# A change to a kernel

A Trainium2 kernel in raw Bass. Each change is traced through the code before it is run; then its result is given, and at the end why.

## The inputs

From the reference program:

~~~python
D_MODEL = 1024
BATCH = 1
SEQ = 256
DEPTH = 4
N_MIXERS = 3
HEAD_DIM = 64
N_HEADS = D_MODEL // HEAD_DIM
MIX_WIDTH = N_HEADS * HEAD_DIM
ROT_DIM = HEAD_DIM // 4
ROPE_THETA = 500000.0
Q_BLOCK = 128
IDX_HEADS = 8
IDX_DIM = 64
IDX_ROT = IDX_DIM // 4
TOPK_MAX = 256
DSA_BLOCK = 32
FOX_HEADS = N_HEADS
MLA_HEADS = N_HEADS
MLA_NOPE = 64
MLA_ROPE = 32
MLA_V = 64
Q_LORA = 384
KV_LORA = 256
D_FF = 2816
ALPHA = (2.0 * DEPTH) ** 0.25
BETA = (8.0 * DEPTH) ** -0.25
LN_EPS = 1e-5
RMS_EPS = 1e-6
N_DSA = (DEPTH + 2) // 3
N_FOX = (DEPTH + 1) // 3
N_MLA = DEPTH // 3
DSA_IN = 3 * MIX_WIDTH + IDX_HEADS * IDX_DIM + IDX_DIM + IDX_HEADS
FOX_IN = 3 * MIX_WIDTH + FOX_HEADS
MLA_IN = Q_LORA + KV_LORA + MLA_ROPE
DEPTH_2 = 1
ATTN_SCALE = HEAD_DIM ** -0.5
SWA_HEADS = 8
SWA_KV_HEADS = 2
SWA_WINDOW = 128
SWA_Q = SWA_HEADS * HEAD_DIM
SWA_KV = SWA_KV_HEADS * HEAD_DIM
SSM_WIDTH = 512
SSM_GROUP = 16
SSM_GROUPS = SSM_WIDTH // SSM_GROUP
SSM_STATE = 64
DT_MIN = 0.001
def setup_inputs(seed=0):
    out = dict(first_inputs(seed))
    for name, value in second_inputs(seed + 1).items():
        if name != "x":
            out[name + "_2"] = value
    return out
def setup_inputs(seed=0):
    import zlib
    import numpy as np
    out = dict(_drawn_inputs(seed))
    spreads = {}
    factors = {'mla_q_norm_g': 8.0,
     'mla_kv_norm_g': 8.0,
     'norm_mix_2': 5.933,
     'sinks_2': 44.072,
     'lam_re_2': 64.0,
     'lam_im_2': 37.856,
     'log_step_2': 39.736,
     'b_re_2': 54.056,
     'b_im_2': 53.712,
     'c_re_2': 54.224,
     'c_im_2': 53.064,
     'norm_ffn_2': 8.699,
     'norm_final_2': 7.992}
    for name, (base, spread) in spreads.items():
        noise = np.random.default_rng([zlib.crc32(name.encode()), seed]).standard_normal(out[name].shape)
        drawn = base * np.exp(spread * noise) if base else spread * noise
        out[name] = __import__('jax').numpy.asarray(drawn.astype(out[name].dtype))
    for name, factor in factors.items():
        out[name] = (out[name] * factor).astype(out[name].dtype)
    return out
~~~

## The kernel

This version passes the check below. Parts that the changes do not touch are left out, as marked.

~~~python
from contextlib import ExitStack
import numpy as np
import concourse.bass as bass
from concourse import mybir
F32 = mybir.dt.float32
F32R = mybir.dt.float32r
ALU = mybir.AluOpType
ACT = mybir.ActivationFunctionType
AX_X = mybir.AxisListType.X
P = 128
S = 256
NT = S // P
DM = 1024
KT = DM // P
# ... lines 15 to 22 left out
SLOTS = 5
# ... lines 24 to 62 left out
NORMED = dict(var_ready=2, rstd_ready=2, nmr_ready=2, xn_act=2, xn_dve=2)
TURNED = dict(t_done=4, xt_dve=4, xt_act=4, xh_ready=4, xl_ready=4, cx_ready=4)
MADE = {
    "init": TURNED,
    "norm": NORMED | TURNED,
    "final": NORMED,
    "ffn": dict(h0_done=FIT, silu_done=2 * FIT, g_made=2 * FIT, gt_done=FIT, gh_ready=FIT, gl_ready=FIT, y0_done=1, y_half=2),
# ... lines 70 to 83 left out
def stages_plan():
    plan = [dict(kind="init", c=2 * ALPHA)]
    for layer in range(DEPTH):
        mix = ("dsa", "fox", "mla", "dsa")[layer]
        plan.append(dict(kind="ffn", w=0, layer=layer, units=3 * FIT))
        plan.append(dict(kind="norm", g=3 * layer, eps=4 * LN_EPS, c=ALPHA))
# ... lines 90 to 97 left out
        plan.append(dict(kind="attn", mix=mix, layer=layer, j=layer // 3, units=units))
        plan.append(dict(kind="oproj", layer=layer, units=4))
        plan.append(dict(kind="norm", g=3 * layer + 1, eps=LN_EPS, c=2 * ALPHA))
        plan.append(dict(kind="ffn", w=1, layer=layer, units=3 * FIT))
        if layer < DEPTH - 1:
            plan.append(dict(kind="norm", g=3 * layer + 2, eps=4 * LN_EPS, c=2 * ALPHA))
    plan += [
        dict(kind="norm", g=12, eps=RMS_EPS, rms=True, lift=4 * LN_EPS),
        dict(kind="attn", mix="col", units=6),
        dict(kind="ssm_in", units=2),
        dict(kind="ssm", units=15),
        dict(kind="glu", units=2),
        dict(kind="branches", units=3),
        dict(kind="oproj2", units=4),
        dict(kind="norm", g=13, eps=RMS_EPS, rms=True),
        dict(kind="ff", units=2 * FK),
        dict(kind="final", eps=RMS_EPS, rms=True),
    ]
    unit, base = 0, {name: n for names in CREDITS.values() for name, n in names.items()}
    for n, st in enumerate(plan):
        st.setdefault("units", 0)
        st["u"] = unit
        st["base"] = dict(base)
        st["prev"] = plan[n - 1] if n else None
        st["next"] = plan[n + 1] if n + 1 < len(plan) else None
        unit += st["units"]
# ... lines 124 to 129 stand in the diff
            mla, col = st["mix"] == "mla", st["mix"] == "col"
            fills = (2 if mla else 1.5) * NH // 2
            made.update(x_filled0=int(fills), x_filled1=int(fills), x_moved0=int(fills), x_moved1=int(fills))
            made.update(qk_moved=3 * NG if mla else 8, v_moved=2 if col else 2 * NG if mla else NG)
            if st["mix"] in ("dsa", "mla"):
                made["rope_done"] = NG
        for k, n in made.items():
# ... lines 137 to 139 left out
def ring(plan, parts):
    start = {st["kind"]: st["u"] for st in plan}
    sines = next(st["u"] for st in plan if st["kind"] == "ffn" and st["layer"] == DEPTH - 1 and st["w"] == 1)
    free, held, turns = list(range(SLOTS)), {}, {}
    slot, before, nth, ahead = [], [], [], []
# ... lines 145 to 161 left out
    back = next(u for u in range(start["oproj2"], len(parts)) if slot[u] == MIXED)
# ... lines 163 to 168 left out
def filler_begin(n):
    return next(i for i in range(-1, 16) if filler_chunks(i) > 4 * n)
# ... lines 171 to 175 left out
        self.eng, self.sem, self.n = eng, sem, 0
# ... lines 177 to 184 left out
def build(nc, a, out, plan, n_units):
    T = tables()
    with ExitStack() as ctx:
# ... lines 188 to 190 left out
        def sem(name):
            if name not in sems:
                sems[name] = ctx.enter_context(nc.semaphore(name))
            return sems[name]
# ... lines 195 to 202 left out
        xT = sb("xT", [P, KT, S])
        xh = sb("xh", [P, KT, S], F32R)
        xl = sb("xl", [P, KT, S], F32R)
# ... lines 206 to 225 left out
        bias = sb("bias", [P, 3 * P])
# ... lines 227 to 235 left out
        gains = sb("gains", [P, P])
        shifts = sb("shifts", [P, P])
# ... lines 238 to 258 left out
        kr = sb("kr", [P, NT, RP])
        zf = gt[:, 0, 0:3 * NT * NH].rearrange("p (n t h) -> p n t h", n=3, t=NT)
        m8z = gt[:, 1, 0:3 * NT * NH].rearrange("p (n t h) -> p n t h", n=3, t=NT)
        ps = ctx.enter_context(nc.psum_tensor("ps", [P, 8, 512], F32))
        y = ps[:, 0:4, :].rearrange("p (t n) c -> p t n c", t=NT)
# ... lines 264 to 272 stand in the diff
            bank = ((5, 6), (7, 4))[t][k // 3]
            return ps[:, bank, (k % 3) * P:(k % 3 + 1) * P]
        def by_half(t):
            return qk_tm[:, 0:1024].rearrange("p (m t c) -> p t m c", m=2, t=NT)[:, t]
        def s_flat(t):
# ... lines 278 to 301 left out
        def qk_slot(st, i, k=0):
# ... lines 303 to 326 left out
        def cosT(j):
            o = (xn[:, :, :].rearrange("p t c -> p (t c)") if j < 8 else xT[:, :, :].rearrange("p k s -> p (k s)"))
# ... lines 329 to 357 left out
        def split_lo(dve, v):
            for u in range(split_to["lo"], min(v + 1, n_units)):
                w = widths[u]
                dve.wait_ge(sem("hi_ready"), u + 1)
                dve.tensor_tensor(lo(u)[:, 0:w], raw[:, (slot[u] + 1) % SLOTS, 0:w], hi(u)[:, 0:w].bitcast(F32),
                                  ALU.subtract).then_inc(sem("lo_ready"), 1)
            split_to["lo"] = max(split_to["lo"], v + 1)
        def split_lo_half(dve, u, h):
            assert split_to["lo"] == u
            w = widths[u] // 2
            c = slice(h * w, (h + 1) * w)
            dve.wait_ge(sem("hi_ready"), u + 1)
            last = dve.tensor_tensor(lo(u)[:, c], raw[:, (slot[u] + 1) % SLOTS, c], hi(u)[:, c].bitcast(F32), ALU.subtract)
# ... lines 371 to 376 left out
        def sources(st):
            kind, L = st["kind"], st.get("layer")
            out_ = []
            if kind == "ffn":
# ... lines 381 to 452 left out
        slot, before, nth, ahead, sines_u, mixed_u, held_u = ring(plan, [0 if u == 0 else src.shape[2] if len(src.shape) == 4 else 1
                                                                       for u, src in enumerate(units)])
# ... lines 455 to 476 left out
            return pe.matmul(o, al, bh, start=False, stop=stop, skip_group_check=True)
        def feature_major(pe, o, u, c0, kts, width, h=None, l=None, ks=None):
            h, l = (xh, xl) if h is None else (h, l)
            for k in (range(kts) if ks is None else ks):
# ... lines 481 to 489 stand in the diff
                low()
                for i, k in enumerate(ks):
                    c = i * width + c0
                    last = pe.matmul(o, xl[:, k0 + k, t * P:(t + 1) * P], hi(u)[:, c:c + n], start=False,
                                     stop=final and i == len(ks) - 1, skip_group_check=True)
                return last
            for i, k in enumerate(ks):
                if only is not None and i != only:
                    continue
                c = i * width + c0
                last = mm3(pe, o, xh[:, k0 + k, t * P:(t + 1) * P], xl[:, k0 + k, t * P:(t + 1) * P],
                           hi(u)[:, c:c + n], lo(u)[:, c:c + n], first and i == 0, final and i == len(ks) - 1)
            return last
        def down(pe, u, src, k0, t, c, ns=range(2)):
            for n in ns:
                c0 = c * DM + n * 512
                last = mm3(pe, y[:, t, n, :], src[0][:, k0 + c, t * P:(t + 1) * P], src[1][:, k0 + c, t * P:(t + 1) * P],
                           hi(u)[:, c0:c0 + 512], lo(u)[:, c0:c0 + 512], False, False)
# ... lines 508 to 513 left out
        def residual(pe, cx_ready, t, ks=range(KT)):
            pe.wait_ge(sem("cx_ready"), cx_ready + 2 * t - 2)
            for k in ks:
# ... lines 517 to 525 left out
        def _(sp):
# ... lines 527 to 530 left out
            first = raw[:, (slot[0] + 1) % SLOTS, :].rearrange("p (k h c) -> p k h c", k=4, h=2)
            for k in range(4):
                sp.dma_start(first[:, k], units[0][:, k]).then_inc(sem(f"first{k}"), 16)
# ... lines 534 to 565 left out
            for t in range(NT):
                for n in range(2):
                    c = slice(512 * n, 512 * n + 512)
# ... lines 569 to 572 left out
        def _(pool):
            def rope(buf, off, half, table, A, H, n):
# ... lines 575 to 584 left out
                pool.tensor_tensor(x1, tmp[0], tmp[1], ALU.subtract)
# ... lines 586 to 592 left out
            for st in plan:
# ... lines 594 to 601 left out
                if kind == "ffn" and u == 0:
                    pool.wait_ge(sem("consts"), N_CONSTS)
                if kind in ("norm", "final", "init") and "lift" not in st:
                    for t in range(NT):
                        if kind != "init":
                            pool.wait_ge(sem("var_ready"), b("var_ready", 0) + t + 1)
# ... lines 608 to 614 stand in the diff
                    n = st["j"]
                    pool.wait_ge(sem("ix_moved"), 2 * n + 2)
                    pool.wait_ge(sem("ix_kw"), n + 1)
                    rope(qk_tm[:, 0:1024].rearrange("p (a h d) -> p a h d", a=4, h=4), 0, 8, rope_p, 4, 4, ropes)
                    kid = qk_tm[:, 1024:1280].rearrange("p (t h d) -> p t h d", t=NT, h=2)
# ... lines 620 to 622 left out
                if kind == "ffn" and st["u"] == sines_u:
# ... lines 624 to 641 left out
                if kind == "ssm":
                    pc = Chain(pool, sem("ssm_pool"))
                    for n in range(15):
# ... lines 645 to 653 left out
                        pool.tensor_tensor(h[:, 0, :], pa[:, 0, :], pb[:, 1, :], ALU.subtract)
# ... lines 655 to 665 left out
                if kind == "attn":
# ... lines 667 to 674 left out
                    def scale(g):
# ... lines 676 to 680 left out
                    for i in range(NP):
                        scale(2 * i)
                        scale(2 * i + 1)
# ... lines 684 to 692 left out
        def _(act):
# ... lines 694 to 696 left out
            act.activation(esk[:, 0, :], mhalf[:, :], ACT.Identity)
            def steps(part):
# ... lines 699 to 704 left out
                if part == 2:
# ... lines 706 to 709 left out
                    act.activation(prm[:, CO, :], prm[:, T0, :], ACT.Sin, scale=-1.0, bias=halfpi[:, :]).then_inc(sem("prm_act"), 1)
            for st in plan:
                kind, B, u, prev = st["kind"], st["base"], st["u"], st["prev"]
                b = B.get
                def normal(t):
                    act.wait_ge(sem("nmr_ready"), b("nmr_ready", 0) + t + 1)
                    act.activation(xn[:, t, 0:512], y[:, t, 0, :], ACT.Identity, bias=nmr[:, t:t + 1],
                                   scale=rstd[:, t, 0:1]).then_inc(sem("xn_act"), 1)
                def turned(t):
                    tok = slice(t * P, (t + 1) * P)
                    for h in range(2):
                        m = 2 * t + h
                        if kind == "init" and m == 1:
                            for n in range(4):
                                act.wait_ge(sem(f"first{n}"), 16)
                                act.activation(hi(0)[:, 512 * n:512 * n + 512], raw[:, (slot[0] + 1) % SLOTS, 512 * n:512 * n + 512],
# ... lines 726 to 731 stand in the diff
                                last = act.activation(xT[:, k, tok], tb(st, t, k), ACT.Copy)
                            else:
                                last = act.activation(xT[:, k, tok], tb(st, t, k), ACT.Identity,
                                                      bias=0.0 if "rms" in st else shifts[:, g:g + 1], scale=gains[:, g:g + 1])
                        last.then_inc(sem("xt_act"), 1)
                        act.wait_ge(sem("xt_dve"), b("xt_dve", 0) + m + 1)
                        act.wait_ge(sem("xt_act"), b("xt_act", 0) + m + 1)
                        act.activation(xh[:, 4 * h:4 * h + 4, tok], xT[:, 4 * h:4 * h + 4, tok], ACT.Copy).then_inc(sem("xh_ready"), 1)
                if kind == "init":
# ... lines 741 to 743 left out
                    for h in range(2):
                        c = slice(1024 * h, 1024 * h + 1024)
# ... lines 746 to 748 left out
                if "lift" in st:
                    split_hi(act, u + 1)
                    for t in range(NT):
                        act.wait_ge(sem("lift_made"), 2 * t + 2)
                        act.activation(xT[:, :, t * P:(t + 1) * P], xn[:, t, :].rearrange("p (k s) -> p k s", k=KT), ACT.Square,
                                       accum_out=sm[:, t, 0:1]).then_inc(sem("lift_sum"), 1)
                        act.wait_ge(sem("rstd_ready"), b("rstd_ready") + 2 * t + 2)
                        act.activation(lifted(t, 0), xn[:, t, 0:512], ACT.Identity, scale=rstd[:, t, 1:2]).then_inc(sem("xn_act"), 1)
                        turned(t)
                        split_hi(act, u + 2)
                elif kind == "norm":
# ... lines 760 to 765 left out
                    if st["next"]["kind"] in ("latent", "index", "forget"):
# ... lines 767 to 771 left out
                if kind == "ffn":
# ... lines 773 to 800 left out
                if kind == "index":
# ... lines 802 to 812 left out
                    for h in range(8):
# ... lines 814 to 818 left out
                        act.activation(pr[:, h % 2, :], ps[:, 3 + h % 4, 0:3 * P], ACT.Relu, scale=0.125).then_inc(sem("ix_relu"), 1)
                if kind == "forget":
# ... lines 821 to 828 left out
                    act.activation(m8z[:, 1], m8z[:, 0], ACT.Exp, scale=-1.0).then_inc(sem("fg_a"), 1)
                    act.wait_ge(sem("fg_a"), 2)
                    act.activation(m8z[:, 2], m8z[:, 1], ACT.Ln, bias=1.0).then_inc(sem("fg_l"), 1)
                if kind == "latent":
                    split_hi(act, u + ahead[u])
                    for t in range(NT):
                        tok = slice(t * P, (t + 1) * P)
# ... lines 836 to 838 left out
                        act.activation(xn[:, t, QL:QL + KVL], ps[:, 2 * t + 1, 0:KVL], ACT.Identity, scale=rstd[:, t, 1:2]).then_inc(sem("la_cn"), 1)
                        act.wait_ge(sem("la_t"), 2 * t + 2)
                        for k in (3, 4):
                            last = act.activation(xT[:, k, tok], latent_bank(t, k), ACT.Identity, scale=gains[:, 112 + k:113 + k])
                        last.then_inc(sem("la_c"), 1)
                        act.wait_ge(sem("la_c"), 2 * t + 2)
                        act.activation(xh[:, 0:5, tok], xT[:, 0:5, tok], ACT.Copy).then_inc(sem("la_ch"), 1)
                        if t == 0:
                            split_hi(act, u + 1 + ahead[u])
                if kind == "attn":
# ... lines 849 to 873 left out
                    def exps(g):
# ... lines 875 to 878 left out
                        act.activation(pr[:, h, 0:P], s_sb[:, h, 0:P], ACT.Exp, bias=nb[:, h, 0:1],
                                       scale=sc, accum_out=sm[:, h, 0:1])
                        act.activation(pr[:, h, P:], s_sb[:, h, P:], ACT.Exp, bias=nb[:, h, 1:2],
                                       scale=sc, accum_out=sm[:, h, 1:2]).then_inc(sem("exp_done"), 1)
# ... lines 883 to 895 left out
                    else:
                        split_hi(act, u + 3 if col else unit_of(st, 1, 0))
                        if col:
                            act.wait_ge(sem("angles"), 1)
                            act.wait_ge(sem("xl_ready"), b("xl_ready"))
# ... lines 901 to 903 left out
                            act.activation(o, o, ACT.Sin, scale=-1.0, bias=halfpi[:, :]).then_inc(sem("trig"), 1)
# ... lines 905 to 909 left out
                        if col:
                            act.wait_ge(sem("trig"), 3)
                            act.activation(o, o, ACT.Sin, scale=-1.0, bias=halfpi[:, :]).then_inc(sem("trig"), 1)
# ... lines 913 to 1036 left out
                if kind == "branches":
# ... lines 1038 to 1040 left out
                    for m in range(4):
                        act.wait_ge(sem("mixed"), m + 1)
                        act.activation(xh[:, 2 * m:2 * m + 2, :], block_of(mixed, m).rearrange("p (k s) -> p k s", k=2), ACT.Copy).then_inc(sem("mix_hi"), 1)
                if kind == "ff":
# ... lines 1045 to 1053 left out
                    def high(k0):
# ... lines 1055 to 1058 left out
                        else:
                            act.wait_ge(sem("sq_done"), k0 + 1)
                            src = xT[:, 2 * j:2 * j + 2, :]
# ... lines 1062 to 1076 left out
        def _(dve):
# ... lines 1078 to 1082 left out
            def steps(part):
# ... lines 1084 to 1086 left out
                if part == 1:
                    dve.wait_ge(sem("g_t"), 1)
                    dve.tensor_copy(gains[:, 0:121], ps[:, 7, 0:121])
                    dve.tensor_copy(shifts[:, :], ps[:, 7, 128:256])
# ... lines 1091 to 1095 left out
                if part == 2:
# ... lines 1097 to 1109 left out
                    tt(R_(PHL), R_(PHR), R_(PHH), ALU.subtract).then_inc(sem("prm_ready"), 1)
                if part == 3:
# ... lines 1112 to 1121 left out
                    for out_, x1, x2_, op in ((FR, (NR, LR), (NI, LI), ALU.add), (FI, (NI, LR), (NR, LI), ALU.subtract)):
# ... lines 1123 to 1128 left out
                    for n, (g1, g2, op) in enumerate(((fr, fi, ALU.subtract), (fi, fr, ALU.add))):
# ... lines 1130 to 1132 left out
            def diagonal(c0, r, half):
                v = flat[half * 64:half * 64 + 64, c0:c0 + 1152].rearrange("p (j c) -> p j c", j=4)
                o = 1024 - c0 if c0 else 0
# ... lines 1136 to 1143 left out
            for st in plan:
# ... lines 1145 to 1158 left out
                    dve.tensor_scalar(ve[:, t, 0:1], mv[:, t, 1:2], st["eps"], None, ALU.add).then_inc(sem("var_ready"), 1)
                def normal(t):
                    dve.wait_ge(sem("rstd_ready"), b("rstd_ready", 0) + t + 1)
                    dve.scalar_tensor_tensor(out=nmr[:, t:t + 1], in0=mv[:, t, 0:1], scalar=0.0 if "rms" in st else -1.0,
                                             in1=rstd[:, t, 0:1], op0=ALU.mult, op1=ALU.mult).then_inc(sem("nmr_ready"), 1)
# ... lines 1164 to 1173 stand in the diff
                                last = dve.tensor_copy(xT[:, k, tok], tb(st, t, k))
                            else:
# ... lines 1176 to 1189 stand in the diff
                            c = slice(512 * n, 512 * n + 512)
                            dve.wait_ge(sem("hi_ready" if n == 3 else "first_hi"), 1 if n == 3 else n + 1)
                            dve.tensor_tensor(lo(0)[:, c], raw[:, (slot[0] + 1) % SLOTS, c], hi(0)[:, c].bitcast(F32),
                                              ALU.subtract).then_inc(sem("lo_ready" if n == 3 else "first_lo"), 1)
                        split_to["lo"] = 1
                    turned(0, first_low)
                    turned(1)
                    for h in range(2):
                        c = slice(1024 * h, 1024 * h + 1024)
                        dve.wait_ge(sem("hi_ready" if h else "first_hi"), 2 if h else 4)
                        dve.tensor_tensor(lo(1)[:, c], raw[:, (slot[1] + 1) % SLOTS, c], hi(1)[:, c].bitcast(F32),
                                          ALU.subtract).then_inc(sem("lo_ready" if h else "first_lo"), 1)
                    split_to["lo"] = 2
                    split_lo(dve, ahead[0] - 1)
                if "lift" in st:
                    def centred(t):
                        for n in range(2):
                            ch.link(dve.scalar_tensor_tensor(out=xn[:, t, 512 * n:512 * n + 512], in0=y[:, t, n, :], scalar=mv[:, t, 0:1],
                                                             in1=lift_gain[:, 512 * n:512 * n + 512], op0=ALU.subtract, op1=ALU.mult))
# ... lines 1209 to 1215 left out
                    def made(t):
# ... lines 1217 to 1225 left out
                    def scaled(t):
                        dve.wait_ge(sem("rstd_ready"), b("rstd_ready") + 2 * t + 2)
                        dve.wait_ge(sem("lift_made"), 2 * t + 2)
                        dve.tensor_scalar(lifted(t, 1), xn[:, t, 512:], rstd[:, t, 1:2], None, ALU.mult).then_inc(sem("xn_dve"), 1)
# ... lines 1230 to 1234 left out
                    made(0)
# ... lines 1236 to 1242 left out
                    made(1)
# ... lines 1244 to 1248 left out
                elif kind == "norm":
                    def between():
                        if prev["kind"] == "oproj" or prev["kind"] == "ffn" and ahead[u] == 3:
# ... lines 1252 to 1256 left out
                    if prev["kind"] == "oproj" or prev["kind"] == "ffn" and ahead[u] == 3:
# ... lines 1258 to 1262 left out
                    if st["next"]["kind"] in ("latent", "index", "forget"):
# ... lines 1264 to 1267 left out
                if kind == "final":
                    dve.wait_ge(sem("gain_in"), 16)
                    for t in range(NT):
# ... lines 1271 to 1280 left out
                        for n in range(2):
                            c = slice(512 * n, 512 * n + 512)
                            dve.scalar_tensor_tensor(out=xn[:, t, c], in0=y[:, t, n, :], scalar=rstd[:, t, 0:1], in1=qk_tm[:, c],
                                                     op0=ALU.mult, op1=ALU.mult).then_inc(sem("out_ready"), 1)
                if kind == "ffn":
                    A, D = ffn_units(u)
                    for i in range(FIT):
# ... lines 1288 to 1304 left out
                        dve.tensor_tensor(ol[:, c:c + 2, :], ps[:, 6, :].rearrange("p (c s) -> p c s", c=2),
                                          oh[:, c:c + 2, :].bitcast(F32), ALU.subtract).then_inc(sem("gl_ready"), 1)
# ... lines 1307 to 1356 left out
                if kind == "forget":
# ... lines 1358 to 1367 left out
                    dve.tensor_tensor(zf[:, 2], zf[:, 1], m8z[:, 2], ALU.subtract).then_inc(sem("fg_lf"), 1)
                    dve.wait_ge(sem("fg_cum"), 1)
                    ch.step(dve.tensor_copy(cum[0:16, :], ps[0:16, 7, 0:S]))
                    dve.tensor_tensor(cum[32:48, :], ps[0:16, 7, 0:S], cum[0:16, :].bitcast(F32), ALU.subtract).then_inc(sem("fg_sel"), 1)
                if kind == "latent":
# ... lines 1373 to 1392 left out
                    def moved(t):
                        tok = slice(t * P, (t + 1) * P)
# ... lines 1395 to 1399 left out
                        dve.tensor_tensor(xl[:, 0:5, tok], xT[:, 0:5, tok], xh[:, 0:5, tok].bitcast(F32), ALU.subtract).then_inc(sem("la_cl"), 1)
# ... lines 1401 to 1410 left out
                if kind == "attn":
# ... lines 1412 to 1456 left out
                    def low(i):
                        dve.wait_ge(sem("oh_ready"), b("oh_ready", 0) + i + 1)
                        dve.tensor_tensor(ol[:, i, :], ps[:, 7, 0:S], oh[:, i, :].bitcast(F32), ALU.subtract).then_inc(sem("ol_ready"), 1)
# ... lines 1460 to 1545 left out
                if kind == "ssm":
# ... lines 1547 to 1564 left out
                    def glow(q):
                        dve.wait_ge(sem("gel_hi"), q + 1)
                        dve.tensor_tensor(bl[:, q, :], acc[:, 0:S], bh[:, q, :].bitcast(F32), ALU.subtract).then_inc(sem("gel_lo"), 1)
# ... lines 1568 to 1580 left out
                    for n in range(16):
# ... lines 1582 to 1590 left out
                        dve.tensor_tensor(X[:, 1, :], X[:, 1, :], tb2[:, 0, :], ALU.subtract).then_inc(sem("w_made"), 1)
# ... lines 1592 to 1608 left out
                        if n == 15:
# ... lines 1610 to 1616 left out
                            dve.tensor_tensor(h[:, 0, :], pa[:, 0, :], pb[:, 1, :], ALU.subtract)
# ... lines 1618 to 1634 left out
                if kind == "glu":
                    def made(m):
# ... lines 1637 to 1639 left out
                    def made_low(m):
                        dve.wait_ge(sem("glu_hi"), m + 1)
                        dve.tensor_tensor(ol[:, 2 * m:2 * m + 2, :], qkT[:, m, :].rearrange("p (k s) -> p k s", k=2),
                                          oh[:, 2 * m:2 * m + 2, :].bitcast(F32), ALU.subtract).then_inc(sem("glu_lo"), 1)
                    split_lo(dve, u + 2)
                    made(0)
                    made_low(0)
                    made(1)
                    split_lo(dve, u + 3)
                    made_low(1)
                if kind == "branches":
                    split_lo(dve, u + 4)
                    dve.wait_ge(sem("gate_sig"), 12)
                    for J in range(2):
# ... lines 1654 to 1659 left out
                        for m in (2 * J, 2 * J + 1):
                            dve.wait_ge(sem("mix_hi"), m + 1)
                            dve.tensor_tensor(xl[:, 2 * m:2 * m + 2, :], block_of(mixed, m).rearrange("p (k s) -> p k s", k=2),
                                              xh[:, 2 * m:2 * m + 2, :].bitcast(F32), ALU.subtract).then_inc(sem("mix_lo"), 1)
                if kind == "ff":
                    U, D = ff_units(u)
                    def square(k0):
# ... lines 1667 to 1671 left out
                        else:
                            r = r.rearrange("p (k s) -> p k s", k=2)
                            dve.tensor_tensor(xT[:, 2 * j:2 * j + 2, :], r, r, ALU.mult).then_inc(sem("sq_done"), 1)
                    def low(k0):
                        j = k0 % 3
                        dve.wait_ge(sem("fh_ready"), k0 + 1)
                        src = ps[:, 7 - 2 * k0, :].rearrange("p (c s) -> p c s", c=2) if k0 < 2 else xT[:, 2 * j:2 * j + 2, :]
                        dve.tensor_tensor(ol[:, 2 * j:2 * j + 2, :], src, oh[:, 2 * j:2 * j + 2, :].bitcast(F32),
                                          ALU.subtract).then_inc(sem("fl_ready"), 1)
# ... lines 1681 to 1684 left out
                    low(0)
                    low(1)
                    for k0 in range(2, FK):
                        square(k0)
                        split_lo(dve, U(k0) + ahead[u])
                        low(k0)
                        split_lo(dve, U(k0) + 1 + ahead[u])
        @block.tensor
        def _(pe):
# ... lines 1694 to 1699 left out
                pe.matmul(ps[:, 0, 0:P], ones[:, :], ones[:, :], start=True, stop=True)
            def turn_norm(st, t):
                n = st["base"].get
                for h, name in ((0, "xn_act"), (1, "xn_dve")):
                    if st["kind"] == "init":
# ... lines 1705 to 1710 stand in the diff
                    for k in range(4 * h, 4 * h + 4):
                        if t and k == 6 and st["next"]["kind"] == "ff":
                            pe.wait_ge(sem("xt_act"), n("xt_act", 0) + 3)
                        src = lifted(t, h)[:, k % 4 * P:(k % 4 + 1) * P] if "lift" in st else xn[:, t, k * P:(k + 1) * P]
                        last = pe.transpose(tb(st, t, k), src, ident[:, :])
# ... lines 1716 to 1725 left out
            for st in plan:
                kind, B, u, prev = st["kind"], st["base"], st["u"], st["prev"]
                b = B.get
                def x_ready(t, h):
                    pe.wait_ge(sem("xl_ready"), b("xl_ready") - 3 + 2 * t + h)
                def high_ready(t, h):
                    pe.wait_ge(sem("xh_ready"), b("xh_ready") - 3 + 2 * t + h)
# ... lines 1733 to 1741 stand in the diff
                            pe.wait_ge(sem("gl_ready"), b("gl_ready", 0) + i)
                        for c in range(2):
                            for t in range(NT):
                                last = pe.transpose(ps[:, 6, c * S + t * P:c * S + t * P + P], gt[:, t, c * P:(c + 1) * P], ident[:, :])
                        last.then_inc(sem("gt_done"), 1)
# ... lines 1747 to 1751 left out
                    if u == 0:
                        turn_norm(prev, 0)
                        high_ready(0, 0)
# ... lines 1755 to 1762 left out
                        high_ready(1, 0)
# ... lines 1764 to 1771 left out
                        high_ready(1, 1)
                        used(up(0, 1, 1))
                    else:
                        high_ready(0, 0)
                        unit_ready(pe, A(0))
                        up(0, 0, 0)
                        high_ready(0, 1)
                        unit_ready(pe, A(0) + 1)
                        up(0, 1, 0).then_inc(sem("h0_done"), 1)
# ... lines 1781 to 1787 stand in the diff
                        for m in range(2):
                            unit_ready(pe, A(i) + m)
                            for t in range(NT):
                                if i == 1 and m == 0 and t:
# ... lines 1792 to 1834 left out
                    if "lift" not in st["next"]:
                        turn_norm(st["next"], 0)
# ... lines 1837 to 1840 left out
                if kind == "index":
                    n = st["j"]
                    for t in range(NT):
                        for m in range(2):
                            high_ready(t, m)
                            unit_ready(pe, u + m)
                            last = token_major(pe, ps[:, t, :], u + m, 0, 512, t, range(4), 512, k0=4 * m, first=m == 0,
                                               final=m == 1, low=lambda: x_ready(t, m))
                            if t == 0 and m:
                                turn_norm(prev, 1)
                                unit_ready(pe, u + 2)
                                token_major(pe, ps[:, 2, 0:72], u + 2, 0, 72, 0, range(KT), 72)
# ... lines 1853 to 1856 left out
                    used(token_major(pe, ps[:, 2, 72:144], u + 2, 0, 72, 1, range(KT), 72))
                if kind == "forget":
                    for t in range(NT):
                        for m in range(2):
                            high_ready(t, m)
                            unit_ready(pe, u + m)
                            last = token_major(pe, ps[:, t, :], u + m, 0, 512, t, range(4), 512, k0=4 * m, first=m == 0,
                                               final=m == 1, low=lambda: x_ready(t, m))
                            if t == 0 and m:
                                turn_norm(prev, 1)
                                unit_ready(pe, u + 2)
                                token_major(pe, ps[:, 3, 0:16], u + 2, 0, 16, 0, range(KT), 16)
                            if t:
                                used(last)
                    used(token_major(pe, ps[:, 3, 16:32], u + 2, 0, 16, 1, range(KT), 16))
                if kind == "latent":
                    def latents(t, m, ks):
                        high_ready(t, int(m > 0))
                        unit_ready(pe, u + m)
                        for n, (c0, w) in enumerate(((0, QL), (QL, KVL + RP))):
                            last = token_major(pe, ps[:, 2 * t + n, 0:w], u + m, c0, w, t, range(len(ks)), MLA_IN,
                                               k0=ks[0], first=m == 0, final=m == 2, low=lambda: x_ready(t, int(m > 0)))
# ... lines 1879 to 1886 left out
                    for t in range(NT):
                        for m, ks in parts:
                            last = latents(t, m, ks)
# ... lines 1890 to 1898 left out
                if kind == "attn":
# ... lines 1900 to 1902 left out
                    op = st["next"]["u"]
                    tms = [tm(q)[:, 0:2 * NT * 4 * D].rearrange("p (a t h d) -> p a t h d", a=2, t=NT, h=4) for q in range(NG)]
                    def wide(q, j, t):
# ... lines 1906 to 1910 left out
                        last = token_major(pe, ps[:, t, :], v, 0, 512, t, range(4), 512, k0=4 * j, first=j == 0, final=j == 1)
                        if t:
                            used(last)
                    def narrow(q, t, ks=range(KT)):
# ... lines 1915 to 1921 left out
                        last = token_major(pe, ps[:, 2, t * 256:(t + 1) * 256], v, 0, 256, t, range(KT), 256)
                        if t:
                            used(last)
                    def latent_q(q, t):
# ... lines 1926 to 1930 left out
                        low = (lambda: pe.wait_ge(sem("la_cl"), 2)) if q == 0 and t else None
# ... lines 1932 to 1947 left out
                    def turn(i):
# ... lines 1949 to 1957 left out
                        for k in range(2 if mla else 1):
                            bank = turn_bank(st, i, k)
# ... lines 1960 to 1972 left out
                            last.then_inc(sem(f"x_filled{bank}"), 1)
                    def scores(i):
# ... lines 1975 to 1982 left out
                        for h in range(2 if mla else 1):
                            bank = turn_bank(st, i, h)
                            pe.wait_ge(sem(f"x_moved{bank}"), b(f"x_moved{bank}", 0) + turn_nth(st, i) + 1)
# ... lines 1986 to 2026 left out
                    def ssm_input(n):
                        m, f, ks = n // 4, n // 2 % 2, range(4 * (n % 2), 4 * (n % 2) + 4)
# ... lines 2029 to 2039 left out
                    if col:
                        def first_wide(t, j):
                            high_ready(t, j)
                            unit_ready(pe, u + j)
                            last = token_major(pe, ps[:, t, :], u + j, 0, 512, t, range(4), 512, k0=4 * j, first=j == 0, final=j == 1,
                                               low=lambda: x_ready(t, j))
# ... lines 2046 to 2056 left out
                        pe.wait_ge(sem("xt_dve"), b("xt_dve"))
                        pe.wait_ge(sem("xt_act"), b("xt_act"))
# ... lines 2059 to 2085 left out
                    else:
                        if st["mix"] == "dsa":
# ... lines 2088 to 2103 left out
                            for j in range(4):
                                if j % 2 == 0:
                                    last = token_major(pe, ps[:, j // 2, :], unit_of(st, 0, 1), 0, 512, j // 2, range(4), 512, k0=4,
                                                       first=False, final=True)
# ... lines 2108 to 2305 left out
                def glu_part(m, h, ks):
                    v = next(p for p in plan if p["kind"] == "glu")["u"] + m
                    unit_ready(pe, v)
                    pe.wait_ge(sem("gel_lo"), ks[-1] + 1)
# ... lines 2310 to 2318 left out
                if kind == "ssm":
                    def chunk(c):
# ... lines 2321 to 2333 left out
                        else:
# ... lines 2335 to 2343 left out
                            last = feature_major(pe, ps[:, 6 + g % 2, f * S:(f + 1) * S], v, f * P, KT, 256,
                                                 ks=range(4 * (part % 2), 4 * (part % 2) + 4))
# ... lines 2346 to 2418 left out
                if kind == "branches":
# ... lines 2420 to 2424 left out
                    for J in range(2):
# ... lines 2426 to 2430 left out
                        for f in range(4):
                            bank = ((1, 2), (4, 5))[J][f // 2]
                            last = feature_major(pe, ps[:, bank, (f % 2) * S:(f % 2 + 1) * S], v, f * P, 4, 512, h=oh, l=ol)
                        used(last)
                if kind == "ff":
                    U, D = ff_units(u)
                    def rows(k0, t):
                        unit_ready(pe, U(k0))
                        last = token_major(pe, ps[:, 4 + t, 256 * k0:256 * k0 + 256], U(k0), 0, 256, t, range(KT), 256,
                                           low=None if k0 else lambda: x_ready(t, 1))
# ... lines 2441 to 2512 left out
~~~

## The check

Each version is built for the chip and then run in the instruction-level simulator with its race detector on. The run must end, and the outputs must be finite and agree with the reference within bounds. A version can fail by a data race, a semaphore race, a deadlock, NaN or inf, wrong values, a read of memory that it has not written, or a refusal by the build. The simulator fills memory that was never written with NaN and refuses most reads of bytes that still belong to an earlier tile. The race detector takes semaphore waits and drains, with what follows from them, as order. Queue order serves between TensorE's matmuls and transposes, except in the row-tile case below; on another engine it does not order a compute instruction's write after an earlier compute instruction's read, whatever the distance. It also counts as data races, when nothing orders them, two engines on one PSUM bank and 32-partition quadrant, reads included; two matmuls from different row tiles of one tiling mode into one bank and quadrant; and two Pool instructions in which different Q7 cores both read or both write the same 16 partitions, the cores being counted from each operand's start partition. A wait on an engine's compute instruction covers its earlier compute instructions. Most reads of SBUF or PSUM bytes last written under another tensor's name are refused, padding included.

## Change 1, to the kernel above

~~~diff
--- before.py
+++ after.py
@@ -124,6 +124,8 @@
         made = dict(MADE.get(st["kind"], {}))
         if st["kind"] == "norm" and "rms" in st:
             made.pop("cx_ready")
+        if st["kind"] == "norm" and st["next"]["kind"] == "ffn":
+            made.update(xt_act=2, xh_half=2, xt_half=2)
         if "lift" in st:
             made.update(var_ready=4, rstd_ready=4, nmr_ready=0)
         if st["kind"] == "attn":
@@ -264,9 +266,10 @@
         def tb(st, t, k):
             if t and st["next"]["kind"] == "ff":
                 return ps[:, (5, 6, 7, 6)[k // 2], (k % 2 + k // 6 * 2) * P:][:, 0:P]
-            first = 2 if t and st["next"]["kind"] == "ffn" else 4
-            bank = (first, 5, 6, 7)[k // 2]
+            bank = ((2, 3, 6, 7) if t and st["next"]["kind"] == "ffn" else (4, 5, 6, 7))[k // 2]
             return ps[:, bank, (k % 2) * P:(k % 2 + 1) * P]
+        def by_pairs(st, t):
+            return t and st["kind"] == "norm" and st["next"]["kind"] == "ffn"
         def kv_bank(q, j):
             return 7 if q == 0 and j == 2 else 2
         def latent_bank(t, k):
@@ -481,9 +484,11 @@
                 c = k * width + c0
                 last = mm3(pe, o, hi(u)[:, c:c + P], lo(u)[:, c:c + P], h[:, k, :], l[:, k, :], k == 0, k == kts - 1)
             return last
-        def token_major(pe, o, u, c0, n, t, ks, width, k0=0, first=True, final=True, only=None, low=None):
+        def token_major(pe, o, u, c0, n, t, ks, width, k0=0, first=True, final=True, only=None, low=None, middle=None):
             if low:
                 for i, k in enumerate(ks):
+                    if i == 2 and middle:
+                        middle()
                     x, c = xh[:, k0 + k, t * P:(t + 1) * P], i * width + c0
                     pe.matmul(o, x, hi(u)[:, c:c + n], start=first and i == 0, stop=False, skip_group_check=True)
                     pe.matmul(o, x, lo(u)[:, c:c + n], start=False, stop=False, skip_group_check=True)
@@ -608,7 +613,8 @@
                             pool.tensor_tensor(rstd[:, t, 0:1], ve[:, t, 0:1], mhalf[:, 0:1], ALU.pow).then_inc(sem("rstd_ready"), 1)
                         for h in range(0 if "rms" in st else 2):
                             pool.wait_ge(sem("xt_dve"), b("xt_dve", 0) + 2 * t + h + 1)
-                            pool.wait_ge(sem("xt_act"), b("xt_act", 0) + 2 * t + h + 1)
+                            if not by_pairs(st, t):
+                                pool.wait_ge(sem("xt_act"), b("xt_act", 0) + 2 * t + h + 1)
                             pool.tensor_scalar(cx[:, 4 * h:4 * h + 4, t * P:(t + 1) * P], xT[:, 4 * h:4 * h + 4, t * P:(t + 1) * P],
                                                st["c"], 1.0, ALU.mult, ALU.mult).then_inc(sem("cx_ready"), 1)
                 if kind == "index":
@@ -726,6 +732,16 @@
                                                ACT.Copy).then_inc(sem("hi_ready" if n == 3 else "first_hi"), 1)
                             split_to["hi"] = 1
                         act.wait_ge(sem("t_done"), b("t_done", 0) + m + 1)
+                        if by_pairs(st, t):
+                            for k in range(4 * h, 4 * h + 4):
+                                g = 8 * st["g"] + k
+                                if k == 4 * h + 2:
+                                    act.wait_ge(sem("xt_half"), b("xt_half", 0) + h + 1)
+                                last = act.activation(xh[:, k, tok], tb(st, t, k), ACT.Identity, bias=shifts[:, g:g + 1], scale=gains[:, g:g + 1])
+                                if k == 4 * h + 1:
+                                    last.then_inc(sem("xh_half"), 1)
+                            last.then_inc(sem("xh_ready"), 1)
+                            continue
                         for k in (4 * h + 2, 4 * h + 3):
                             g = 8 * st.get("g", 0) + k
                             if kind == "init":
@@ -1164,10 +1180,21 @@
                     dve.wait_ge(sem("nmr_ready"), b("nmr_ready", 0) + t + 1)
                     dve.tensor_scalar(xn[:, t, 512:], y[:, t, 1, :], rstd[:, t, 0:1], nmr[:, t:t + 1],
                                       ALU.mult, ALU.add).then_inc(sem("xn_dve"), 1)
+                def rest(t, h):
+                    tok = slice(t * P, (t + 1) * P)
+                    dve.wait_ge(sem("xh_ready"), b("xh_ready", 0) + 2 * t + h + 1)
+                    dve.tensor_tensor(xl[:, 4 * h:4 * h + 4, tok], xT[:, 4 * h:4 * h + 4, tok],
+                                      xh[:, 4 * h:4 * h + 4, tok].bitcast(F32), ALU.subtract).then_inc(sem("xl_ready"), 1)
                 def turned(t, between=None, ahead_of_last=None):
                     tok = slice(t * P, (t + 1) * P)
                     for h in range(2):
                         dve.wait_ge(sem("t_done"), b("t_done", 0) + 2 * t + h + 1)
+                        if by_pairs(st, t):
+                            for k in (4 * h + 2, 4 * h + 3):
+                                g = 8 * st["g"] + k
+                                last = dve.tensor_scalar(xT[:, k, tok], tb(st, t, k), gains[:, g:g + 1], shifts[:, g:g + 1], ALU.mult, ALU.add)
+                            last.then_inc(sem("xt_half"), 1)
+                            dve.wait_ge(sem("xh_half"), b("xh_half", 0) + h + 1)
                         for k in (4 * h, 4 * h + 1):
                             g = 8 * st.get("g", 0) + k
                             if kind == "init":
@@ -1176,14 +1203,14 @@
                                 last = dve.tensor_scalar(xT[:, k, tok], tb(st, t, k), gains[:, g:g + 1],
                                                          0.0 if "rms" in st else shifts[:, g:g + 1], ALU.mult, ALU.add)
                         last.then_inc(sem("xt_dve"), 1)
-                    for h in range(2):
+                        if by_pairs(st, t):
+                            rest(t, h)
+                    for h in range(0 if by_pairs(st, t) else 2):
                         if h and between:
                             between()
                         if h and ahead_of_last:
                             ahead_of_last()
-                        dve.wait_ge(sem("xh_ready"), b("xh_ready", 0) + 2 * t + h + 1)
-                        dve.tensor_tensor(xl[:, 4 * h:4 * h + 4, tok], xT[:, 4 * h:4 * h + 4, tok],
-                                          xh[:, 4 * h:4 * h + 4, tok].bitcast(F32), ALU.subtract).then_inc(sem("xl_ready"), 1)
+                        rest(t, h)
                 if kind == "init":
                     def first_low():
                         for n in range(4):
@@ -1705,6 +1732,8 @@
                         pe.wait_ge(sem(f"x{t}_loaded"), 16 if t else 32)
                     else:
                         pe.wait_ge(sem(name), n(name, 0) + t + 1)
+                        if by_pairs(st, t) and h == 0:
+                            pe.wait_ge(sem("xn_dve"), n("xn_dve", 0) + 2)
                     if t:
                         pe.wait_ge(sem("xt_dve"), n("xt_dve", 0) + h + 1)
                         pe.wait_ge(sem("xt_act"), n("xt_act", 0) + h + 1)
@@ -1733,9 +1762,10 @@
                 if kind == "ffn":
                     A, D = ffn_units(u)
                     def up(i, m, t, only=None):
+                        middle = (lambda: high_ready(t, m)) if i == 0 and t and u else None
                         low = (lambda: x_ready(t, m)) if i == 0 and only is None else None
                         return token_major(pe, ps[:, 4 + t, :], A(i) + m, 0, 512, t, range(4), 512,
-                                           k0=4 * m, first=m == 0, final=m == 1, only=only, low=low)
+                                           k0=4 * m, first=m == 0, final=m == 1, only=only, low=low, middle=middle)
                     def gturn(i):
                         pe.wait_ge(sem("g_made"), b("g_made", 0) + 2 * i + 2)
                         if i:
@@ -1781,7 +1811,7 @@
                         turn_norm(prev, 1)
                         residual(pe, b("cx_ready"), 0)
                         for m in range(2):
-                            high_ready(1, m)
+                            pe.wait_ge(sem("xh_half"), b("xh_half") - 1 + m)
                             used(up(0, m, 1))
                     residual(pe, b("cx_ready"), 1)
                     for i in range(1, FIT):
~~~

### Trace

1. The hunks in order.
 - Plan: for a norm whose next is ffn, `made.update(xt_act=2, xh_half=2, xt_half=2)`.
 - `tb`: the t=1 banks become (2,3,6,7) instead of (2,5,6,7). `by_pairs` is new.
 - `token_major`: a `middle` callback before i == 2.
 - Pool: the `xt_act` wait is dropped for by_pairs.
 - ScalarE `turned`: by_pairs writes `xh` straight from PSUM, increments `xh_half` and `xh_ready`, then `continue`.
 - VectorE: `rest` is split out. The by_pairs path writes all four k of `xT`, increments `xt_half`, waits for `xh_half`, and calls `rest` inside the loop.
 - TensorE `turn_norm`: an extra `xn_dve` wait at h == 0.
 - TensorE ffn: `up` gets `middle`, and the t=1 wait moves to `xh_half`.

2. Do the counts agree? For such a norm, ScalarE at t=0 increments `xt_act` for m=0 and m=1, which makes 2; at t=1 it `continue`s before the increment. `xh_half` and `xt_half` increment once per h, also 2. TensorE waits for `b("xh_half") - 1 + m`, with the base taken after the norm: m=0 needs the first increment and m=1 the second. `turn_norm` at t=1 waits for `xt_act` n+1 and n+2, which are the t=0 increments. The accumulation lines 137 to 139 are left out; with the plain running sum that `base` suggests, the counts close.

3. Every ffn with u != 0 follows a norm in the plan, so `b("xh_half")` has an entry there. For the u == 0 ffn, prev is init; that branch keeps `high_ready`, and `middle` is None because `u` is 0. `by_pairs` tests the kind before `st["next"]`, so final, which has no next stage, does not fault.

4. Is bank 3 free for the t=1 transposes? Banks 2 and 3 are `y[:, 1, 0]` and `y[:, 1, 1]`. ScalarE reads bank 2 in `normal(1)`, closed by the `xn_act` wait n+2. VectorE reads bank 3 in `normal(1)`, closed by the new `pe.wait_ge(sem("xn_dve"), n("xn_dve", 0) + 2)`, which also covers earlier VectorE statistics.

5. Do ScalarE and VectorE meet in a bank? At h=0 ScalarE reads k=0,1 in bank 2 while VectorE reads k=2,3 in bank 3. ScalarE enters bank 3 only after `xt_half`, VectorE enters bank 2 only after `xh_half`. At h=1 the same exchange happens on 6 and 7. TensorE meanwhile writes banks 6 and 7 (its h=1 transposes, during the exchange on 2 and 3), then 0 and 1 (residual 0) and 5 (`up`). No pair meets.

6. Can `residual(1)` overwrite banks 2 and 3 while ScalarE still reads them, now that pool no longer waits for `xt_act`? Before it, `up(0, 0, 1)` calls `middle`, that is `high_ready(1, 0)`, which waits for `xh_ready` base-1: ScalarE's h=0 reads are done. VectorE's reads are covered through `x_ready` and `cx_ready`. `cx` itself reads `xT` after `xt_dve`, and VectorE now writes all four k ahead of that increment. Closed.

7. Does the exchange deadlock? VectorE: t_done, k=2,3, `xt_half`, wait for `xh_half`. ScalarE: t_done, k=0,1, `xh_half`, wait for `xt_half`, k=2,3, `xh_ready`. Each increment comes before the wait of the other side. The h=1 transposes need only t=0 counts. No cycle. Whether a `between` or `ahead_of_last` was passed to `turned(1)` here stands in left-out lines.

8. TensorE's early start: `xh_half` covers k=4h and 4h+1, and `middle` at i == 2 guards the other two. `x_ready` guards `xl`. The operands match what has been written.

9. What orders VectorE's reads in `rest`? It reads `xT[:, 4 * h:4 * h + 4, tok]`. For t=1, h=0 the VectorE stream is:
 - `tensor_scalar` to xT k=2, then to k=3, incrementing `xt_half`;
 - wait for `xh_half`;
 - `tensor_scalar` to xT k=0, then to k=1, incrementing `xt_dve`;
 - wait for `xh_ready` (base + 3);
 - `tensor_tensor` reading xT k=0..3.
 Is the write of k=0,1 ordered before that read by a semaphore?

10. Follow `xh_ready` back. It is incremented by ScalarE's k=3 activation. On that path ScalarE waited for `t_done` and for `xt_half` base + h + 1. `xt_half` is incremented by VectorE's k=3 write, which precedes the k=0,1 writes. ScalarE never waits for `xt_dve` in the new branch: `continue` skips `act.wait_ge(sem("xt_dve"), b("xt_dve", 0) + m + 1)`. So `xh_ready` can reach its value before VectorE has finished, or even started, xT k=0 and 1. On VectorE no line of `rest` waits for `xt_dve`.

11. In the old path the order was there by transit: VectorE wrote k=0,1 and incremented `xt_dve`, ScalarE waited for `xt_dve` and only then copied `xT` to `xh` and incremented `xh_ready`, which VectorE awaited. Taking ScalarE's `xh` from PSUM removes that link. The t=0 path still has it.

12. Might VectorE's own queue order serve? The Trainium skill's VectorE page says that the drain after each operation does not make a same-engine read-after-write safe: a following copy of the tail of a tile just written was measured to see stale columns, and a semaphore is needed. For two compute instructions of one engine on the same bytes, the check lets queue order serve only between TensorE's matmuls and transposes, the row-tile case apart. The kernel itself agrees: `scaled` has VectorE wait on its own `lift_made`, `ch.step` guards `cum` before its read, and ScalarE waits for its own `xt_act` before it reads `xT`.

13. The write of k=1 is the instruction immediately before the subtract, with at most a satisfied wait between them, so no intervening operation helps. The pair recurs at h=1 with k=4,5, and in every norm that precedes an ffn. The k=2,3 writes are ordered through `xt_half` and `xh_ready`, so the gap is exactly k=4h and 4h+1.

14. Values: `xh` is rounded from ScalarE's affine and `xl` is `xT - xh` from VectorE's affine, so their sum still follows `xT`. Operands are legal: ScalarE and VectorE read PSUM in fp32 and write SBUF. No other fault is in sight.

15. Weighing: counts, banks and progress hold. The missing order between VectorE's xT write and its read in `rest` exists on every schedule, because no semaphore path connects them. The first occurrence is the layer-0 norm before the second ffn. The forecast is a data race on `xT`, reported by the detector.

Verdict before the run: it fails with a data race (chance of passing: 7 in 100).

### Result

The version failed with a data race.

~~~text
RaceCondition: Single-core race (core 0)
READ(xT) without proper synchronization with prior op WRITE(xT) which is DVE instruction #379, but this READ is only synchronized with DVE instructions through #378.
Prior Instruction I-5360 : DVE TensorScalarPtr wait:S[xh_half]>=1 out=[dt.float32@xT_set+128:[[2048, 128], [1, 128]]] in=[dt.float32@ps_set+1024:[[4096, 128], [1, 128]], dt.float32@gains_set+8:[[128, 128], [1, 1]], dt.float32@shifts_set+8:[[128, 128], [1, 1]]] op0=AluOpType.mult reverse0=False op1=AluOpType.add reverse1=False apply_transpose=False is_tensor_scalar_addr=False is_scalar_tensor_tensor=False is_tensor_tensor_scan=False negate_second_output=False 
Current Instruction I-5363 : DVE TensorTensor wait:S[xh_ready]>=11 out=[dt.float32r@xl_set+128:[[2048, 128], [256, 4], [1, 128]]] in=[dt.float32@xT_set+128:[[2048, 128], [256, 4], [1, 128]], dt.float32@xh_set+128:[[2048, 128], [256, 4], [1, 128]]] op=AluOpType.subtract  update:S[xl_ready]++1
~~~

## Trying a fix

Steps 9 to 12 found it. The prior instruction I-5360, which waits for `xh_half` >= 1, is VectorE's k=0 write of `xT`. The current I-5363, waiting for `xh_ready` >= 11, is `rest(1, 0)`. The repair must make VectorE wait for its own `xt_dve` before `rest`.

~~~diff
--- before.py
+++ after.py
@@ -1205,4 +1205,5 @@
                         last.then_inc(sem("xt_dve"), 1)
                         if by_pairs(st, t):
+                            dve.wait_ge(sem("xt_dve"), b("xt_dve", 0) + 2 * t + h + 1)
                             rest(t, h)
                     for h in range(0 if by_pairs(st, t) else 2):
~~~

At t=1 the wait asks for base + 3 and then base + 4, the counts that the k=1 and k=5 writes just above bring, so all of VectorE's `xT` writes precede the subtract. The increment stands before the wait on the same engine, so no cycle arises. The printed bank exchange and the counts hold. The remaining risk is a later fault, likely around a skipped `between` or `ahead_of_last` in left-out lines; it weighs little. Chance of passing: 86 in 100.

The patched version passed the check.

The run confirms that the added wait closes the reported race and that no second fault stood behind it in the simulator; the patched version was not run on a chip. The patch cures the fault and gives up no part of the change: the wait asks only for writes that the subtract reads. The forecast's "all of VectorE's `xT` writes precede the subtract" is true of that half's four k alone; at h=0 the writes of k=4 to 7 come later. Its "must" is too strict: a wait of ScalarE for `xt_dve` before the activation that increments `xh_ready` would also carry the order.

## Why change 1 failed

Before the change, ScalarE waited for `xt_dve` before copying `xT` into `xh`, and that carried the order to VectorE's subtract.

The hazard is real on a chip as a class. The same page says that one intervening VectorE operation removes it, and the k=1 write stands between the k=0 write and the subtract, so the pair left open on a chip is the k=1 write and the subtract. Whether that pair would return stale values was not run, and the measured cases differ from it.

The trace in hindsight. Steps 9, 10 and 12 decided it, and they hold. The word "satisfied" in step 13 is unsupported: the `xh_ready` wait may still hold VectorE until ScalarE's last activation of the half ends. The patched version keeps the bank exchange, the counts and the `xh_half` early start, so its passing supports steps 2 and 4 to 8, apart from one sentence of step 7. "The h=1 transposes need only t=0 counts" is true of `xt_dve` and `xt_act` alone: they also wait for `xn_dve` n+2, which VectorE's `normal(1)` makes, and the lines that place `normal(1)` before `turned(1)` are left out. Steps 2 and 7 rested partly on left-out lines, as they said; step 12's `lift_made` and `ch.step` examples also rest partly on left-out lines, without saying so.

To carry over. When a change takes a value out of another engine's round trip, check whether that trip was also the only semaphore order between a write by VectorE, or by another engine whose queue order does not serve, and that engine's own later read of the same bytes.
